# Attention softmax denominators moved from VectorE accumulation to column-tiled TensorE sums in PSUM, with single-bank output and sum accumulators evacuated to SBUF

A Trainium2 kernel in raw Bass for eight cores, reviewed for correctness before it was run.

## The reference

~~~python
import jax, jax.numpy as jnp
from jax import lax
import numpy as np
D_MODEL = 1024
BATCH = 8
SEQ = 4096
DEPTH = 1
DEC_BATCH = 2
DEC_SEQ = 8192
PAST_LEN = 128
N_META = 16
N_FOURIER_GROUPS = 4
FOURIER_GROUP_DIM = D_MODEL // 8
FOURIER_DIM = N_FOURIER_GROUPS * FOURIER_GROUP_DIM
N_HEADS = 8
QK_NOPE_DIM = 128
QK_ROPE_DIM = 64
QK_HEAD_DIM = QK_NOPE_DIM + QK_ROPE_DIM
V_HEAD_DIM = 128
Q_LORA_RANK = D_MODEL // 2
KV_LORA_RANK = D_MODEL // 4
ATTN_DIM = N_HEADS * V_HEAD_DIM
D_FF = ((-(-8 * D_MODEL // 3) + 255) // 256) * 256
ROPE_THETA = 10000.0
NORM_EPS = 1e-6
Q_BLOCK = 128
ATTN_SCALE = QK_HEAD_DIM ** -0.5
IN_SPLITS = (
    FOURIER_DIM,
    FOURIER_DIM + Q_LORA_RANK,
    FOURIER_DIM + Q_LORA_RANK + KV_LORA_RANK,
    FOURIER_DIM + Q_LORA_RANK + KV_LORA_RANK + QK_ROPE_DIM,
    FOURIER_DIM + Q_LORA_RANK + KV_LORA_RANK + QK_ROPE_DIM + D_MODEL,
)
IN_PROJ_DIM = IN_SPLITS[-1] + D_MODEL
kernel_name = "fnet_mla_gated_hybrid_encoder"
def _rmsnorm(x, g):
    xf = x.astype(jnp.float32)
    y = xf * lax.rsqrt(jnp.mean(xf * xf, axis=-1, keepdims=True) + NORM_EPS)
    return (y * g.astype(jnp.float32)).astype(x.dtype)
def _rope_tables(length):
    inv = 1.0 / (ROPE_THETA ** (jnp.arange(0, QK_ROPE_DIM, 2, dtype=jnp.float32) / QK_ROPE_DIM))
    ang = jnp.arange(length, dtype=jnp.float32)[:, None] * inv[None, :]
    return jnp.cos(ang), jnp.sin(ang)
def _apply_rope(x, cos, sin):
    xf = x.astype(jnp.float32)
    x1, x2 = jnp.split(xf, 2, axis=-1)
    c = cos[None, :, None, :]
    s = sin[None, :, None, :]
    return jnp.concatenate([x1 * c - x2 * s, x2 * c + x1 * s], axis=-1).astype(x.dtype)
def _attend(q, k, v):
    s = jnp.einsum("bthd,blhd->bhtl", q, k).astype(jnp.float32) * ATTN_SCALE
    p = jax.nn.softmax(s, axis=-1)
    return jnp.einsum("bhtl,blhd->bthd", p.astype(v.dtype), v)
def _fourier_mixer(u):
    b, l, _ = u.shape
    ug = u.astype(jnp.float32).reshape(b, l, N_FOURIER_GROUPS, FOURIER_GROUP_DIM)
    yf = jnp.fft.fft2(ug, axes=(1, 3), norm="ortho").real
    return yf.reshape(b, l, FOURIER_DIM).astype(u.dtype)
def _mla_mixer(c_q, c_kv, k_r, cos, sin, q_norm_g, kv_norm_g, w_uq, w_ukv):
    b, l, _ = c_q.shape
    q = (_rmsnorm(c_q, q_norm_g) @ w_uq).reshape(b, l, N_HEADS, QK_HEAD_DIM)
    q_nope, q_rope = jnp.split(q, [QK_NOPE_DIM], axis=-1)
    kv = (_rmsnorm(c_kv, kv_norm_g) @ w_ukv).reshape(b, l, N_HEADS, QK_NOPE_DIM + V_HEAD_DIM)
    k_nope, v = jnp.split(kv, [QK_NOPE_DIM], axis=-1)
    k_rope = _apply_rope(k_r[:, :, None, :], cos, sin)
    q = jnp.concatenate([q_nope, _apply_rope(q_rope, cos, sin)], axis=-1)
    k = jnp.concatenate([k_nope, jnp.broadcast_to(k_rope, (b, l, N_HEADS, QK_ROPE_DIM))], axis=-1)
    meta_out = _attend(q[:, :N_META], k, v)
    s_real = l - N_META
    nb = s_real // Q_BLOCK
    qb = q[:, N_META:].reshape(b, nb, Q_BLOCK, N_HEADS, QK_HEAD_DIM).transpose(1, 0, 2, 3, 4)
    ob = lax.map(lambda qq: _attend(qq, k, v), qb)
    real_out = ob.transpose(1, 0, 2, 3, 4).reshape(b, s_real, ATTN_DIM)
    return jnp.concatenate([meta_out.reshape(b, N_META, ATTN_DIM), real_out], axis=1)
def _layer(x, cos, sin, norm1_g, w_in, q_norm_g, kv_norm_g, w_uq, w_ukv, w_fourier_out,
           w_attn_out, w_o, norm2_g, w_ffn_gate, w_ffn_up, w_ffn_down):
    h = _rmsnorm(x, norm1_g)
    z = h @ w_in
    u_f, c_q, c_kv, k_r, g_a, g_b = jnp.split(z, list(IN_SPLITS), axis=-1)
    y_a = _fourier_mixer(u_f) @ w_fourier_out
    y_b = _mla_mixer(c_q, c_kv, k_r, cos, sin, q_norm_g, kv_norm_g, w_uq, w_ukv) @ w_attn_out
    merged = jax.nn.sigmoid(g_a) * y_a + jax.nn.sigmoid(g_b) * y_b
    x = x + merged @ w_o
    h2 = _rmsnorm(x, norm2_g)
    return x + (jax.nn.silu(h2 @ w_ffn_gate) * (h2 @ w_ffn_up)) @ w_ffn_down
def _trunk(x, meta_tokens, norm1_g, w_in, q_norm_g, kv_norm_g, w_uq, w_ukv, w_fourier_out,
           w_attn_out, w_o, norm2_g, w_ffn_gate, w_ffn_up, w_ffn_down, final_norm_g):
    b = x.shape[0]
    meta = jnp.broadcast_to(meta_tokens.astype(x.dtype)[None], (b, N_META, D_MODEL))
    h = jnp.concatenate([meta, x], axis=1)
    cos, sin = _rope_tables(h.shape[1])
    for i in range(DEPTH):
        h = _layer(h, cos, sin, norm1_g[i], w_in[i], q_norm_g[i], kv_norm_g[i], w_uq[i], w_ukv[i],
                   w_fourier_out[i], w_attn_out[i], w_o[i], norm2_g[i], w_ffn_gate[i],
                   w_ffn_up[i], w_ffn_down[i])
    h = _rmsnorm(h, final_norm_g)
    return h[:, N_META:]
def setup_inputs(seed: int = 0) -> dict:
    key = jax.random.key(seed)
    ks = jax.random.split(key, 20)
    def w(k, shape, fan_in):
        return jax.random.normal(k, shape, jnp.float32) * (fan_in ** -0.5)
    def g(k, shape):
        return 1.0 + 0.02 * jax.random.normal(k, shape, jnp.float32)
    return {
        "x_prompt": jax.random.normal(ks[0], (BATCH, SEQ, D_MODEL), jnp.float32),
        "x_sample": jax.random.normal(ks[1], (DEC_BATCH, DEC_SEQ, D_MODEL), jnp.float32),
        "meta_tokens": jax.random.normal(ks[2], (N_META, D_MODEL), jnp.float32),
        "norm1_g": g(ks[3], (DEPTH, D_MODEL)),
        "w_in": w(ks[4], (DEPTH, D_MODEL, IN_PROJ_DIM), D_MODEL),
        "q_norm_g": g(ks[5], (DEPTH, Q_LORA_RANK)),
        "kv_norm_g": g(ks[6], (DEPTH, KV_LORA_RANK)),
        "w_uq": w(ks[7], (DEPTH, Q_LORA_RANK, N_HEADS * QK_HEAD_DIM), Q_LORA_RANK),
        "w_ukv": w(ks[8], (DEPTH, KV_LORA_RANK, N_HEADS * (QK_NOPE_DIM + V_HEAD_DIM)), KV_LORA_RANK),
        "w_fourier_out": w(ks[9], (DEPTH, FOURIER_DIM, D_MODEL), FOURIER_DIM),
        "w_attn_out": w(ks[10], (DEPTH, ATTN_DIM, D_MODEL), ATTN_DIM),
        "w_o": w(ks[11], (DEPTH, D_MODEL, D_MODEL), D_MODEL),
        "norm2_g": g(ks[12], (DEPTH, D_MODEL)),
        "w_ffn_gate": w(ks[13], (DEPTH, D_MODEL, D_FF), D_MODEL),
        "w_ffn_up": w(ks[14], (DEPTH, D_MODEL, D_FF), D_MODEL),
        "w_ffn_down": w(ks[15], (DEPTH, D_FF, D_MODEL), D_FF),
        "final_norm_g": g(ks[16], (D_MODEL,)),
    }
def reference(x_prompt, x_sample, meta_tokens, norm1_g, w_in, q_norm_g, kv_norm_g, w_uq, w_ukv,
              w_fourier_out, w_attn_out, w_o, norm2_g, w_ffn_gate, w_ffn_up, w_ffn_down,
              final_norm_g):
    y_prompt = _trunk(x_prompt, meta_tokens, norm1_g, w_in, q_norm_g, kv_norm_g, w_uq, w_ukv,
                      w_fourier_out, w_attn_out, w_o, norm2_g, w_ffn_gate, w_ffn_up, w_ffn_down,
                      final_norm_g)
    y_sample = _trunk(x_sample, meta_tokens, norm1_g, w_in, q_norm_g, kv_norm_g, w_uq, w_ukv,
                      w_fourier_out, w_attn_out, w_o, norm2_g, w_ffn_gate, w_ffn_up, w_ffn_down,
                      final_norm_g)
    return (y_prompt, y_sample)
~~~

## The kernel before

This version passed the check below.

Parts that the change does not touch are left out, as marked.

~~~python
import contextlib
import numpy as np
import ml_dtypes
import concourse.bass as bass
import concourse.mybir as mybir
from concourse.bass_utils import run_bass_kernel_spmd
F32 = mybir.dt.float32
BF16 = mybir.dt.bfloat16
AF = mybir.ActivationFunctionType
ALU = mybir.AluOpType
D = 1024
NM = 16
DFF = 2816
EPS = 1e-6
SCALE = 192 ** -0.5
LA, LB = 4112, 8208
DEBUG = False
STOP = None
KLIM = None
SMALL_TABS = False
POOL_EW = "dve"
POOL_AT = "dve"
class Buf:
    __slots__ = ("name", "writer", "readers", "excl")
    def __init__(self, name="", excl=False):
        self.name = name
        self.writer = None
        self.readers = []
        self.excl = excl
class Op:
    __slots__ = ("eng", "fn", "deps", "need_inc", "val", "is_dma", "dsem", "dval")
    def __init__(self, eng, fn, is_dma=False):
        self.eng = eng
        self.fn = fn
# ... lines 35 to 40 left out
ENGS = ("pe", "act", "dve", "pool", "sp")
class Prog:
    def __init__(self, nc, n_dma_sems=48):
# ... lines 44 to 51 left out
        self.final_dmas = []
    def buf(self, name="", excl=False):
        b = Buf(name, excl)
        self.all_bufs.append(b)
# ... lines 56 to 65 left out
    def _flat(x):
# ... lines 67 to 72 left out
        return out
    def op(self, eng, fn, reads=(), writes=(), dma=False):
        o = Op(eng, fn, is_dma=dma)
        reads = self._flat(reads)
# ... lines 77 to 102 left out
        return o
    def dma(self, eng, out_ap, in_ap, reads=(), writes=(), final=False):
        o = self.op(eng, lambda e: e.dma_start(out=out_ap, in_=in_ap), reads, writes, dma=True)
        if final:
# ... lines 107 to 130 left out
    def emit(self):
# ... lines 132 to 147 left out
        with contextlib.ExitStack() as st:
            esem = {e: st.enter_context(nc.semaphore("s_" + e)) for e in ENGS}
            dsem = [st.enter_context(nc.semaphore("d%d" % k)) for k in range(self.n_dma_sems)]
# ... lines 151 to 186 left out
class Rot:
    def __init__(self, P, aps, excl=False):
        self.items = [(ap, P.buf("", excl)) for ap in aps]
        self.i = 0
# ... lines 191 to 211 left out
GEOM = {"A": job_geom(LA), "B": job_geom(LB)}
NGROUPS = {"A": 1, "B": 1}
QN = {"A": 4096, "B": 2048}
GBASE = {"A": 0, "B": 2}
def build_program():
    nc = bass.Bass("TRN2", target_bir_lowering=False)
    P = Prog(nc)
    def din(name, shape, dt=F32):
        return nc.dram_tensor(name, shape, dt, kind="ExternalInput").ap()
    def dscr(name, shape, dt=BF16):
        kind = "ExternalOutput" if DEBUG else "Internal"
        return nc.dram_tensor(name, shape, dt, kind=kind).ap()
# ... lines 224 to 249 left out
    yA = nc.dram_tensor("yA", [4096, D], F32, kind="ExternalOutput").ap()
    yB = nc.dram_tensor("yB", [2048, D], F32, kind="ExternalOutput").ap()
# ... lines 252 to 266 left out
    def sb(name):
        if name not in scr_bufs:
            scr_bufs[name] = P.buf(name)
        return scr_bufs[name]
    def MM(out, lhsT, rhs, start, stop, reads, writes):
        P.op("pe", lambda e: e.matmul(out, lhsT=lhsT, rhs=rhs, start=start, stop=stop), reads, writes)
    def TR(out, in_, ident, reads, writes):
        P.op("pe", lambda e: e.transpose(out=out, in_=in_, identity=ident), reads, writes)
    def ACT(out, in_, func, reads, writes, scale=1.0, bias=0.0, accum_out=None):
        if accum_out is None:
            P.op("act", lambda e: e.activation(out=out, in_=in_, func=func, scale=scale, bias=bias), reads, writes)
        else:
            P.op("act", lambda e: e.activation(out=out, in_=in_, func=func, scale=scale, bias=bias,
                                               accum_out=accum_out), reads, writes)
    def ACTS(out, in_, func, scale_ap, reads, writes):
        P.op("act", lambda e: e.activation(out=out, in_=in_, func=func, scale=scale_ap), reads, writes)
    def COPY(eng, out, in_, reads, writes):
        if eng == "act":
            P.op("act", lambda e: e.copy(out=out, in_=in_), reads, writes)
        else:
            P.op(eng, lambda e: e.tensor_copy(out=out, in_=in_), reads, writes)
    def TT(eng, out, in0, in1, op, reads, writes):
        P.op(eng, lambda e: e.tensor_tensor(out=out, in0=in0, in1=in1, op=op), reads, writes)
    def RECIP(out, in_, reads, writes):
        P.op("dve", lambda e: e.reciprocal(out=out, in_=in_), reads, writes)
    def TSMUL(out, in0, sc, reads, writes):
        P.op("dve", lambda e: e.tensor_scalar_mul(out=out, in0=in0, scalar1=sc), reads, writes)
    evac_ctr = [0]
    def EVAC(out, in_, reads, writes, pref=None):
        evac_ctr[0] += 1
        COPY(pref or ("act" if evac_ctr[0] % 2 else "dve"), out, in_, reads, writes)
    def sbuf(st, name, shape, dt):
        return st.enter_context(nc.sbuf_tensor(name, shape, dt)).ap()
    def psum(st, name, shape, dt=F32):
        return st.enter_context(nc.psum_tensor(name, shape, dt)).ap()
# ... lines 302 to 305 left out
    def load_w(st, scr, R, C, name, nsplit=1):
        t = sbuf(st, nm(name), [128, R // 128, C], BF16)
        src = scr.rearrange("(c p) n -> p c n", p=128)
        nch = R // 128
        bl = []
        for c0 in range(nch):
            b = P.buf(name)
            P.dma("sp", t[:, c0, :], src[:, c0, :], writes=[b])
            bl.append(b)
        return t, bl
    with contextlib.ExitStack() as gst:
        ident = sbuf(gst, "ident", [128, 128], BF16)
        identf = sbuf(gst, "identf", [128, 128], F32)
        ones_bf = sbuf(gst, "ones_bf", [128, 128], BF16)
        ones32 = sbuf(gst, "ones32", [128, 128], F32)
        c128 = sbuf(gst, "c128s", [128, 384], BF16)
        cb = P.buf("const")
        P.op("pool", lambda e: e.memset(identf, 0.0), writes=[cb])
        P.op("pool", lambda e: e.affine_select(out=identf, in_=identf, pattern=[[-1, 128]],
                                               compare_op=ALU.not_equal, fill=1.0, base=0,
                                               channel_multiplier=1), reads=[cb], writes=[cb])
        P.op("dve", lambda e: e.tensor_copy(out=ident, in_=identf), reads=[cb], writes=[cb])
        P.op("pool", lambda e: e.memset(ones32, 1.0), writes=[cb])
        P.op("dve", lambda e: e.tensor_copy(out=ones_bf, in_=ones32), reads=[cb], writes=[cb])
        P.dma("sp", c128, c128_d, writes=[cb])
        class NT:
            def __init__(self, st, nx, ncol=512, npt=2):
                self.xs = Rot(P, [sbuf(st, nm("x"), [128, D], F32) for _ in range(nx)])
                self.stt = Rot(P, [sbuf(st, nm("st"), [128, 2], F32) for _ in range(12)])
                self.xn = Rot(P, [sbuf(st, nm("xn"), [128, D], BF16) for _ in range(4)])
                self.junk = sbuf(st, nm("junk"), [128, D], BF16)
                self.junkb = P.buf()
                self.pT = Rot(P, [psum(st, nm("pT"), [128, 8, 128], BF16) for _ in range(npt)], True)
                self.hTa = [sbuf(st, nm("hT"), [128, 8, ncol], BF16) for _ in range(2)]
                self.hTbs = [[P.buf() for _ in range(4)] for _ in range(2)]
                self.hi = 0
            def prep(self, tiles):
                stg = []
                for ti, (src, r) in enumerate(tiles):
                    x, xb = self.xs.next()
                    P.dma("sp", x[0:r, :], src, writes=[xb])
                    s, sbf = self.stt.next()
                    ACT(self.junk[0:r, :], x[0:r, :], AF.Square, [xb], [self.junkb, sbf], accum_out=s[0:r, 0:1])
                    ACT(s[0:r, 1:2], s[0:r, 0:1], AF.Sqrt, [sbf], [sbf], scale=1.0 / D, bias=EPS)
                    stg.append([x, xb, r, s, sbf, None, None])
                for e_ in stg:
                    x, xb, r, s, sbf = e_[0:5]
                    xn, xnb = self.xn.next()
                    RECIP(s[0:r, 1:2], s[0:r, 1:2], [sbf], [sbf])
# ... lines 355 to 357 left out
            def finish(self, stg):
# ... lines 359 to 361 left out
                xl = []
                for ti, (x, xb, r, s, sbf, xn, xnb) in enumerate(stg):
                    pT, pTb = self.pT.next()
                    for c in range(8):
                        TR(pT[:, c, 0:r], xn[0:r, c * 128:(c + 1) * 128], ident[0:r, 0:r], [xnb, cb], [pTb])
                    EVAC(hT[:, :, col:col + r], pT[:, :, 0:r], [pTb], [hTb[ti]])
                    xl.append((x, xb, r))
# ... lines 369 to 373 left out
        for name, gd, n in (("g1", g1_d, 8), ("gq", gq_d, 4), ("gkv", gkv_d, 2), ("g2", g2_d, 8)):
            t = sbuf(gst, name + "_sb", [128, n], F32)
            b = P.buf(name)
            P.dma("sp", t, gd, writes=[b])
            gains[name] = (t, b)
        wctr = [0]
        def conv_chunk(stage, obuf, engs, stq, dst, src, rc, pieces, gain, d_lo, d_hi):
# ... lines 381 to 385 left out
            for (d0, s0, w) in pieces:
# ... lines 387 to 390 left out
                if gain is None:
                    COPY(eng, o_ap, i_ap, [stb], [obb])
                else:
                    gt, gb = gains[gain]
# ... lines 395 to 422 left out
        BGW = 704
# ... lines 424 to 439 left out
        for job in ("A", "B"):
            G = GEOM[job]
            L, n_full, nb = G["L"], G["n_full"], G["nb"]
            nst = n_full + 1
            with contextlib.ExitStack() as jst:
                ckvT = sbuf(jst, nm("ckvT"), [128, 2, L], BF16)
                kropeT = sbuf(jst, nm("kropeT"), [128, L], BF16)
                krzb = P.buf()
                P.op("dve", lambda e, t=kropeT: e.memset(t, 0.0), writes=[krzb])
                ckvb = [P.buf() for _ in range(nst)]
                krb = [P.buf() for _ in range(nst)]
                with contextlib.ExitStack() as abst:
                    AB = sbuf(abst, nm("AB"), [128, nb, 1024], BF16)
# ... lines 453 to 539 left out
                    if STOP == "K" + job:
                        dA = nc.dram_tensor("dbg_AB", [128, nb, 1024], BF16, kind="ExternalOutput").ap()
                        dC = nc.dram_tensor("dbg_ckv", [128, 2, L], BF16, kind="ExternalOutput").ap()
                        dK = nc.dram_tensor("dbg_kr", [128, L], BF16, kind="ExternalOutput").ap()
# ... lines 544 to 550 left out
                    with contextlib.ExitStack() as st:
# ... lines 552 to 558 left out
                        else:
                            FT0 = sbuf(st, nm("FT0"), [128, 4, 2048], BF16)
                            FT0b = P.buf()
                            FT1b = P.buf()
                            fdst = lambda g, j: (FT0[:, g, j * 512:(j + 1) * 512], FT0b)
                            mdst = lambda g, j: (FT0[:, g, 1024 + j * 512:1024 + (j + 1) * 512], FT1b)
                            sdst = lambda g: (FT0[:, g, 2048 - Ns:2048], FT1b)
                        tabs = Rot(P, [sbuf(st, nm("tab"), [128, 4, 1024], BF16) for _ in range(3)])
                        tsm = sbuf(st, nm("tsm"), [128, nb, 2 * Ns], BF16)
                        tsmb = P.buf()
                        P.dma("sp", tsm, tabs_small[job].rearrange("b p n -> p b n"), writes=[tsmb])
                        p1R = Rot(P, [sbuf(st, nm("p1sb"), [128, 512], F32) for _ in range(2)])
                        fps = psum(st, nm("fps"), [128, 8, 512])
                        fpb = [P.buf("", True) for _ in range(8)]
                        for j in range(nfc):
                            for s4 in range(0, 2 * n_full + 1, 4):
# ... lines 575 to 590 left out
                            for g in range(4):
                                p1, p1b = p1R.next()
                                COPY("act", p1, fps[:, g, :], [fpb[g]], [p1b])
                                d_ap, d_b = fdst(g, j)
                                TT("dve", d_ap, fps[:, 4 + g, :], p1, ALU.add, [fpb[4 + g], p1b], [d_b])
                                d_ap, d_b = mdst(g, j)
                                TT("dve", d_ap, p1, fps[:, 4 + g, :], ALU.subtract, [fpb[4 + g], p1b], [d_b])
                        for g in range(4):
                            reg = fps[:, 0, g * Ns:(g + 1) * Ns]
                            for blk in range(nb):
                                m = 9 if blk == nb - 1 else 128
                                MM(reg, AB[0:m, blk, g * 128:(g + 1) * 128], tsm[0:m, blk, 0:Ns],
                                   blk == 0, False, [ABb[blk][0], tsmb], [fpb[0]])
                                MM(reg, AB[0:m, blk, 512 + g * 128:512 + (g + 1) * 128], tsm[0:m, blk, Ns:2 * Ns],
                                   False, blk == nb - 1, [ABb[blk][1], tsmb], [fpb[0]])
                        for g in range(4):
                            d_ap, d_b = sdst(g)
                            COPY("act", d_ap, fps[:, 0, g * Ns:(g + 1) * Ns], [fpb[0]], [d_b])
                        if job == "A":
                            P.dma("sp", FTs[0], FT0, reads=[FT0b])
# ... lines 611 to 617 left out
                for gi in range(NGROUPS[job]):
                    gg = GBASE[job] + gi
                    QQ = QN[job]
                    nqc = QQ // 512
                    with contextlib.ExitStack() as gst2:
                        cqT = sbuf(gst2, nm("cqT"), [128, 4, QQ], BF16)
                        cqb = [P.buf() for _ in range(nqc)]
                        with contextlib.ExitStack() as st:
                            nt = NT(st, 5, 512, 4)
                            wq, wqb = load_w(st, s_wq, D, 512, "wq")
                            mm = Rot(P, [psum(st, nm("mm"), [128, 512]) for _ in range(4)], True)
                            sqr = Rot(P, [sbuf(st, nm("sq"), [128, 4, 512], BF16) for _ in range(2)])
                            crr = Rot(P, [sbuf(st, nm("cr"), [128, 4, 512], F32) for _ in range(2)])
# ... lines 631 to 634 left out
                            pre = nt.prep(qtiles(0))
                            for qc in range(nqc):
                                hT, hTb, n, _ = nt.finish(pre)
                                if qc + 1 < nqc:
                                    pre = nt.prep(qtiles(qc + 1))
                                sq, sqb = sqr.next()
                                cr, crb = crr.next()
                                for c4 in range(4):
# ... lines 643 to 646 left out
                                    ACT(sq[:, c4, :], ps, AF.Square, [psb], [sqb])
                                    COPY("dve", cr[:, c4, :], ps, [psb], [crb])
                                ps, psb = mm.next()
                                for c4 in range(4):
                                    MM(ps, ones_bf, sq[:, c4, :], c4 == 0, c4 == 3, [sqb, cb], [psb])
                                R, Rb = Rr.next()
                                ACT(R, ps, AF.Sqrt, [psb], [Rb], scale=1.0 / 512, bias=EPS)
                                RECIP(R, R, [Rb], [Rb])
                                for c4 in range(4):
                                    TT("dve", cqT[:, c4, qc * 512:(qc + 1) * 512], cr[:, c4, :], R, ALU.mult,
                                       [crb, Rb], [cqb[qc]])
                        P.barrier()
                        if STOP == "Q" + job:
                            dQ = nc.dram_tensor("dbg_cq", [128, 4, QQ], BF16, kind="ExternalOutput").ap()
                            P.dma("sp", dQ, cqT, final=True)
                            P.emit()
                            return nc
                        with contextlib.ExitStack() as st:
                            wuq, wuqb = load_w(st, s_wuq, 512, 2048, "wuq")
                            wukv, wukvb = load_w(st, s_wukv, 256, 2048, "wukv")
                            aoR = Rot(P, [sbuf(st, nm("ao"), [128, 512], BF16) for _ in range(4)])
                            nkv = 2 if job == "A" else 1
                            nkt = 4 * n_full + 1
                            KhR = Rot(P, [sbuf(st, nm("Kh"), [128, L], BF16) for _ in range(nkv)])
                            VhR = Rot(P, [sbuf(st, nm("Vh"), [128, nkt, 128], BF16) for _ in range(nkv)])
                            rq = sbuf(st, nm("rq"), [64, 2, QQ], F32)
                            rqb = P.buf()
                            P.dma("sp", rq, ropeq[job][:, :, 0:QQ].rearrange("a p n -> p a n"),
                                  writes=[rqb])
                            SR = Rot(P, [psum(st, nm("S"), [128, 2, 512]) for _ in range(2)], True)
                            poR = Rot(P, [psum(st, nm("po"), [128, 512]) for _ in range(2)], True)
                            mm = Rot(P, [psum(st, nm("mm"), [128, 512]) for _ in range(2)], True)
                            PTR = Rot(P, [sbuf(st, nm("PT"), [128, 2, 512], BF16) for _ in range(4)])
                            qnR = Rot(P, [sbuf(st, nm("qn"), [128, 512], BF16) for _ in range(2)])
                            qrR = Rot(P, [sbuf(st, nm("qr"), [128, 512], BF16) for _ in range(2)])
                            for (qr_, qrb_) in qrR.items:
                                P.op("dve", lambda e, t=qr_: e.memset(t, 0.0), writes=[qrb_])
                            t12 = Rot(P, [sbuf(st, nm("t12"), [64, 2, 512], F32) for _ in range(2)])
                            accR = Rot(P, [sbuf(st, nm("acc"), [128, 2, 512], F32) for _ in range(2)])
                            recR = Rot(P, [sbuf(st, nm("rec"), [128, 512], F32) for _ in range(2)])
                            def kvproj(h):
                                Kh, Khb = KhR.next()
                                Vh, Vhb = VhR.next()
                                for s in range(nst):
                                    n = 16 if s == n_full else 512
                                    r0 = 512 * s
                                    ps, psb = mm.next()
                                    for c in range(2):
                                        MM(ps[:, 0:n], wukv[:, c, h * 256:h * 256 + 128], ckvT[:, c, r0:r0 + n],
                                           c == 0, c == 1, [ckvb[s], wukvb[c]], [psb])
                                    EVAC(Kh[:, r0:r0 + n], ps[:, 0:n], [psb], [Khb], "act")
                                    ps, psb = mm.next()
                                    if s == n_full:
                                        for c in range(2):
                                            MM(ps[0:16, 0:128], ckvT[:, c, r0:r0 + 16],
                                               wukv[:, c, h * 256 + 128:h * 256 + 256], c == 0, c == 1,
                                               [ckvb[s], wukvb[c]], [psb])
                                        EVAC(Vh[0:16, 4 * n_full, :], ps[0:16, 0:128], [psb], [Vhb], "dve" if nkv == 1 else "act")
                                    else:
                                        for t in range(4):
                                            for c in range(2):
                                                MM(ps[:, t * 128:(t + 1) * 128],
                                                   ckvT[:, c, r0 + t * 128:r0 + (t + 1) * 128],
                                                   wukv[:, c, h * 256 + 128:h * 256 + 256], c == 0, c == 1,
                                                   [ckvb[s], wukvb[c]], [psb])
                                        EVAC(Vh[:, 4 * s:4 * s + 4, :], ps.rearrange("p (t d) -> p t d", t=4),
                                             [psb], [Vhb], "dve" if nkv == 1 else "act")
                                return Kh, Khb, Vh, Vhb
                            def qproj(h, qc):
                                q0 = qc * 512
                                ps, psb = mm.next()
                                for c in range(4):
                                    MM(ps, wuq[:, c, h * 256:h * 256 + 128], cqT[:, c, q0:q0 + 512],
                                       c == 0, c == 3, [cqb[qc], wuqb[c]], [psb])
                                qn, qnb = qnR.next()
                                COPY("act", qn, ps, [psb], [qnb])
                                tt, ttb = t12.next()
                                for j in range(2):
                                    ps, psb = mm.next()
                                    for c in range(4):
                                        MM(ps[0:64, :], wuq[:, c, h * 256 + 128 + 64 * j:h * 256 + 192 + 64 * j],
                                           cqT[:, c, q0:q0 + 512], c == 0, c == 3, [cqb[qc], wuqb[c]], [psb])
                                    TT("dve", tt[:, j, :], ps[0:64, :], rq[:, j, q0:q0 + 512], ALU.mult,
                                       [psb, rqb], [ttb])
                                qr, qrb = qrR.next()
                                TT(POOL_EW, qr[0:64, :], tt[:, 0, :], tt[:, 1, :], ALU.add, [ttb], [qrb])
                                return qn, qnb, qr, qrb
                            nfull_kb = 4 * n_full
                            npairs = nfull_kb // 2 + 1
                            def emit_S(i, Kh, Khb, qn, qnb, qr, qrb):
                                S, Sb = SR.next()
                                if i == npairs - 1:
                                    k0 = nfull_kb * 128
                                    MM(S[0:16, 0, :], Kh[:, k0:k0 + 16], qn, True, False, [Khb, qnb], [Sb])
                                    MM(S[0:16, 0, :], kropeT[:, k0:k0 + 16], qr, False, True, [krb[n_full], qrb], [Sb])
                                else:
                                    for j in range(2):
                                        k0 = (2 * i + j) * 128
                                        MM(S[:, j, :], Kh[:, k0:k0 + 128], qn, True, False, [Khb, qnb], [Sb])
                                        MM(S[:, j, :], kropeT[:, k0:k0 + 128], qr, False, True, [krb[k0 // 512], qrb], [Sb])
                                return S, Sb
                            def emit_exp(i, S, Sb, acc, accb):
                                PT, PTb = PTR.next()
                                if i == npairs - 1:
                                    ACT(PT[0:16, 0, :], S[0:16, 0, :], AF.Exp, [Sb], [PTb], scale=SCALE)
                                    TT("dve", acc[0:16, 0, :], acc[0:16, 0, :], PT[0:16, 0, :], ALU.add, [accb, PTb], [accb])
                                else:
                                    ACT(PT, S, AF.Exp, [Sb], [PTb], scale=SCALE)
                                    if i == 0:
                                        COPY("dve", acc, PT, [PTb], [accb])
                                    else:
                                        TT("dve", acc, acc, PT, ALU.add, [accb, PTb], [accb])
                                return PT, PTb
                            def emit_pv(i, PT, PTb, Vh, Vhb, po, pob):
                                kp = 2 * i
                                if i == npairs - 1:
                                    MM(po, Vh[0:16, kp, :], PT[0:16, 0, :], False, True, [Vhb, PTb], [pob])
                                else:
                                    for j in range(2):
                                        MM(po, Vh[:, kp + j, :], PT[:, j, :], (kp + j) == 0, False, [Vhb, PTb], [pob])
                            def finalize(h, qc, po, pob, acc, accb):
                                q0 = qc * 512
                                ps, psb = mm.next()
                                MM(ps, ones32, acc[:, 0, :], True, False, [accb, cb], [psb])
                                MM(ps, ones32, acc[:, 1, :], False, True, [accb, cb], [psb])
                                rec, recb = recR.next()
                                RECIP(rec, ps, [psb], [recb])
                                ao, aob = aoR.next()
                                TT("dve", ao, po, rec, ALU.mult, [pob, recb], [aob])
                                ggq = GBASE[job] + qc // 4
                                P.dma("sp", ATs[ggq, :, h, (qc % 4) * 512:(qc % 4 + 1) * 512], ao, reads=[aob])
                            if job == "A" and bg_tasks:
                                bstage = Rot(P, [sbuf(st, nm("bst"), [128, BGW], F32) for _ in range(4)])
                                bobuf = Rot(P, [sbuf(st, nm("bob"), [128, BGW], BF16) for _ in range(4)])
                            its = [(h, qc) for h in range(8) for qc in range(nqc)]
                            kv = {0: kvproj(0)}
                            q_next = qproj(0, 0)
                            pending = None
                            for idx, (h, qc) in enumerate(its):
                                qn, qnb, qr, qrb = q_next
                                Kh, Khb, Vh, Vhb = kv[h]
                                acc, accb = accR.next()
                                po, pob = poR.next()
                                nxt = its[idx + 1] if idx + 1 < len(its) else None
                                S_next = emit_S(0, Kh, Khb, qn, qnb, qr, qrb)
                                for i in range(npairs):
                                    S, Sb = S_next
                                    if i + 1 < npairs:
                                        S_next = emit_S(i + 1, Kh, Khb, qn, qnb, qr, qrb)
                                    if i == 1 and pending is not None:
                                        finalize(*pending)
                                        pending = None
                                    if i == 3 and nxt is not None:
                                        if nxt[0] != h and nkv == 2:
                                            kv[nxt[0]] = kvproj(nxt[0])
                                        q_next = qproj(nxt[0], nxt[1])
                                    PTcur = emit_exp(i, S, Sb, acc, accb)
                                    if i >= 1:
                                        emit_pv(i - 1, PTprev[0], PTprev[1], Vh, Vhb, po, pob)
                                    PTprev = PTcur
                                    if job == "A" and bg_tasks and i in (5, 9, 13):
                                        conv_chunk(bstage, bobuf, ("act",), "sp", *bg_tasks.pop(0))
                                emit_pv(npairs - 1, PTprev[0], PTprev[1], Vh, Vhb, po, pob)
                                pending = (h, qc, po, pob, acc, accb)
                                if nxt is not None and nxt[0] != h and nkv == 1:
                                    kv[nxt[0]] = kvproj(nxt[0])
                            finalize(*pending)
                        P.barrier()
                        if STOP == "At" + job:
                            P.emit()
                            return nc
        if bg_tasks:
            with contextlib.ExitStack() as st:
                stage = Rot(P, [sbuf(st, nm("wst"), [128, BGW], F32) for _ in range(3)])
                obuf = Rot(P, [sbuf(st, nm("wob"), [128, BGW], BF16) for _ in range(3)])
                while bg_tasks:
                    conv_chunk(stage, obuf, ("act", "dve"), "act", *bg_tasks.pop(0))
            P.barrier()
        with contextlib.ExitStack() as st:
            nt = NT(st, 8, 512, 4)
            wgt, wgtb = load_w(st, s_wgt, D, 2048, "wgt", 2)
            wfo, wfob = load_w(st, s_wfo, 512, D, "wfo")
            wao, waob = load_w(st, s_wao, D, D, "wao")
            wo, wob = load_w(st, s_wo, D, D, "wo")
            mm = Rot(P, [psum(st, nm("mm"), [128, 512]) for _ in range(4)], True)
            FTc = Rot(P, [sbuf(st, nm("FTc"), [128, 4, 512], BF16) for _ in range(2)])
            ATc = Rot(P, [sbuf(st, nm("ATc"), [128, 8, 512], BF16) for _ in range(2)])
            sgR = Rot(P, [sbuf(st, nm("sg"), [128, 2, 512], BF16) for _ in range(2)])
# ... lines 835 to 845 left out
            for gg in range(3):
                for qc in range(4):
                    hT, hTb, n, xl = nt.finish(pre)
                    if gg * 4 + qc + 1 < 12:
                        pre = nt.prep(t1tiles(gg * 4 + qc + 1))
                    for (d_, s_, b_) in pend:
                        P.dma("sp", d_, s_, reads=[b_])
                    pend = []
                    ft, ftb = FTc.next()
                    P.dma("sp", ft, FTs[gg, :, :, qc * 512:(qc + 1) * 512], writes=[ftb])
                    at, atb = ATc.next()
                    P.dma("sp", at, ATs[gg, :, :, qc * 512:(qc + 1) * 512], writes=[atb])
                    mT, mTb = mTR.next()
                    for j in range(8):
# ... lines 860 to 868 left out
                        for c in range(4):
                            MM(ps, wfo[:, c, j * 128:(j + 1) * 128], ft[:, c, :], c == 0, c == 3, [ftb, wfob[c]], [psb])
                        TT("dve", tab_[:, 0, :], ps, sg[:, 0, :], ALU.mult, [psb, sgb], [tabb])
                        ps, psb = mm.next()
                        for c in range(8):
                            MM(ps, wao[:, c, j * 128:(j + 1) * 128], at[:, c, :], c == 0, c == 7, [atb, waob[c]], [psb])
                        TT("dve", tab_[:, 1, :], ps, sg[:, 1, :], ALU.mult, [psb, sgb], [tabb])
                        TT(POOL_EW, mT[:, j, :], tab_[:, 0, :], tab_[:, 1, :], ALU.add, [tabb], [mTb])
                    for t in range(4):
                        x1, x1b = x1R.next()
                        x, xb, _r = xl[t]
                        for hh in range(2):
                            ps, psb = mm.next()
                            for c in range(8):
                                MM(ps, mT[:, c, t * 128:(t + 1) * 128], wo[:, c, hh * 512:(hh + 1) * 512],
                                   c == 0, c == 7, [mTb, wob[c]], [psb])
                            TT("dve", x1[:, hh * 512:(hh + 1) * 512], ps, x[:, hh * 512:(hh + 1) * 512], ALU.add,
                               [psb, xb], [x1b])
                        row = gg * 2048 + qc * 512 + t * 128
                        pend.append((x1s[row:row + 128, :], x1, x1b))
            for (d_, s_, b_) in pend:
# ... lines 890 to 894 left out
        TC = 256
        with contextlib.ExitStack() as st:
# ... lines 897 to 900 left out
            gfin = sbuf(st, "gfin_sb", [128, D], F32)
            gfb = P.buf()
            P.dma("sp", gfin, gfin_d, writes=[gfb])
            mm = Rot(P, [psum(st, nm("mm"), [128, 512]) for _ in range(6)], True)
            aTR = Rot(P, [sbuf(st, nm("aT"), [128, 22, TC], BF16)])
            slR = Rot(P, [sbuf(st, nm("sl"), [128, TC], F32) for _ in range(2)])
# ... lines 907 to 909 left out
            junk2 = sbuf(st, nm("junk2"), [128, D], BF16)
            junk2b = P.buf()
            def STT(out, in0, sc, in1, reads, writes):
                P.op("dve", lambda e: e.scalar_tensor_tensor(out=out, in0=in0, scalar=sc, in1=in1,
                                                             op0=ALU.mult, op1=ALU.mult), reads, writes)
            nt2 = TC // 128
            def t2tiles(ci_):
# ... lines 917 to 919 left out
            for ci in range(nch2):
# ... lines 921 to 924 left out
                for (d_, s_, b_) in pend:
                    P.dma("sp", d_, s_, reads=[b_], final=True)
                pend = []
                aT, aTb = aTR.next()
# ... lines 929 to 962 left out
    return nc
def _rope_tab(pos):
    inv = (1.0 / (10000.0 ** (np.arange(0, 64, 2, dtype=np.float32) / np.float32(64)))).astype(np.float32)
    ang = pos.astype(np.float32)[:, None] * inv[None, :]
# ... lines 967 to 971 left out
def _dft_tab(G, qpos, chunk=512):
    L = G["L"]
# ... lines 974 to 1003 left out
_CACHE = {}
def _consts():
# ... lines 1006 to 1011 left out
    GA, GB = GEOM["A"], GEOM["B"]
# ... lines 1013 to 1024 left out
def kernel(x_prompt, x_sample, meta_tokens, norm1_g, w_in, q_norm_g, kv_norm_g, w_uq, w_ukv,
# ... lines 1026 to 1028 left out
    C = _consts()
# ... lines 1030 to 1072 left out
~~~

## The change

The change takes the running softmax-denominator addition off VectorE. For every two pairs of key blocks, four ones-matmuls of 32 columns each add the exponentials into the four 32-partition quadrants of one PSUM bank `sm`. At the end of a query chunk `po` and `sm` are copied to SBUF, and one fp32 matmul with `ones32` holding 1/32 adds the four quadrants and broadcasts the total. The freed VectorE time should let the exponentials and the PV matmuls run closer together.

~~~diff
--- before.py
+++ after.py
@@ -326,8 +326,9 @@
                                                channel_multiplier=1), reads=[cb], writes=[cb])
         P.op("dve", lambda e: e.tensor_copy(out=ident, in_=identf), reads=[cb], writes=[cb])
         P.op("pool", lambda e: e.memset(ones32, 1.0), writes=[cb])
         P.op("dve", lambda e: e.tensor_copy(out=ones_bf, in_=ones32), reads=[cb], writes=[cb])
+        P.op("pool", lambda e: e.memset(ones32, 1.0 / 32.0), reads=[cb], writes=[cb])
         P.dma("sp", c128, c128_d, writes=[cb])
         class NT:
             def __init__(self, st, nx, ncol=512, npt=2):
                 self.xs = Rot(P, [sbuf(st, nm("x"), [128, D], F32) for _ in range(nx)])
@@ -673,17 +674,19 @@
                             rqb = P.buf()
                             P.dma("sp", rq, ropeq[job][:, :, 0:QQ].rearrange("a p n -> p a n"),
                                   writes=[rqb])
                             SR = Rot(P, [psum(st, nm("S"), [128, 2, 512]) for _ in range(2)], True)
-                            poR = Rot(P, [psum(st, nm("po"), [128, 512]) for _ in range(2)], True)
+                            po, pob = psum(st, nm("po"), [128, 512]), P.buf("", True)
+                            sm, smb = psum(st, nm("sm"), [128, 512]), P.buf("", True)
+                            posR = Rot(P, [sbuf(st, nm("pos"), [128, 512], F32) for _ in range(2)])
+                            smsR = Rot(P, [sbuf(st, nm("sms"), [128, 512], F32) for _ in range(2)])
                             mm = Rot(P, [psum(st, nm("mm"), [128, 512]) for _ in range(2)], True)
                             PTR = Rot(P, [sbuf(st, nm("PT"), [128, 2, 512], BF16) for _ in range(4)])
                             qnR = Rot(P, [sbuf(st, nm("qn"), [128, 512], BF16) for _ in range(2)])
                             qrR = Rot(P, [sbuf(st, nm("qr"), [128, 512], BF16) for _ in range(2)])
                             for (qr_, qrb_) in qrR.items:
                                 P.op("dve", lambda e, t=qr_: e.memset(t, 0.0), writes=[qrb_])
                             t12 = Rot(P, [sbuf(st, nm("t12"), [64, 2, 512], F32) for _ in range(2)])
-                            accR = Rot(P, [sbuf(st, nm("acc"), [128, 2, 512], F32) for _ in range(2)])
                             recR = Rot(P, [sbuf(st, nm("rec"), [128, 512], F32) for _ in range(2)])
                             def kvproj(h):
                                 Kh, Khb = KhR.next()
                                 Vh, Vhb = VhR.next()
@@ -744,36 +747,44 @@
                                         k0 = (2 * i + j) * 128
                                         MM(S[:, j, :], Kh[:, k0:k0 + 128], qn, True, False, [Khb, qnb], [Sb])
                                         MM(S[:, j, :], kropeT[:, k0:k0 + 128], qr, False, True, [krb[k0 // 512], qrb], [Sb])
                                 return S, Sb
-                            def emit_exp(i, S, Sb, acc, accb):
+                            def emit_exp(i, S, Sb):
                                 PT, PTb = PTR.next()
                                 if i == npairs - 1:
                                     ACT(PT[0:16, 0, :], S[0:16, 0, :], AF.Exp, [Sb], [PTb], scale=SCALE)
-                                    TT("dve", acc[0:16, 0, :], acc[0:16, 0, :], PT[0:16, 0, :], ALU.add, [accb, PTb], [accb])
                                 else:
                                     ACT(PT, S, AF.Exp, [Sb], [PTb], scale=SCALE)
-                                    if i == 0:
-                                        COPY("dve", acc, PT, [PTb], [accb])
-                                    else:
-                                        TT("dve", acc, acc, PT, ALU.add, [accb, PTb], [accb])
                                 return PT, PTb
-                            def emit_pv(i, PT, PTb, Vh, Vhb, po, pob):
+                            def emit_sums(i, pts):
+                                last = npairs - 2
+                                for u, (PT, PTb) in enumerate(pts):
+                                    for j in range(2):
+                                        g = 2 * u + j
+                                        MM(sm[32 * g:32 * g + 32, :], ones_bf[:, 0:32], PT[:, j, :],
+                                           i == 1, i == last and g > 0, [PTb, cb], [smb])
+                            def emit_pv(i, PT, PTb, Vh, Vhb):
                                 kp = 2 * i
                                 if i == npairs - 1:
                                     MM(po, Vh[0:16, kp, :], PT[0:16, 0, :], False, True, [Vhb, PTb], [pob])
+                                    MM(sm[0:32, :], ones_bf[0:16, 0:32], PT[0:16, 0, :], False, True, [PTb, cb], [smb])
                                 else:
                                     for j in range(2):
                                         MM(po, Vh[:, kp + j, :], PT[:, j, :], (kp + j) == 0, False, [Vhb, PTb], [pob])
-                            def finalize(h, qc, po, pob, acc, accb):
+                            def evacuate():
+                                pos, posb = posR.next()
+                                COPY("dve", pos, po, [pob], [posb])
+                                sms, smsb = smsR.next()
+                                COPY("dve", sms, sm, [smb], [smsb])
+                                return pos, posb, sms, smsb
+                            def finalize(h, qc, pos, posb, sms, smsb):
                                 q0 = qc * 512
                                 ps, psb = mm.next()
-                                MM(ps, ones32, acc[:, 0, :], True, False, [accb, cb], [psb])
-                                MM(ps, ones32, acc[:, 1, :], False, True, [accb, cb], [psb])
+                                MM(ps, ones32, sms, True, True, [smsb, cb], [psb])
                                 rec, recb = recR.next()
                                 RECIP(rec, ps, [psb], [recb])
                                 ao, aob = aoR.next()
-                                TT("dve", ao, po, rec, ALU.mult, [pob, recb], [aob])
+                                TT("dve", ao, pos, rec, ALU.mult, [posb, recb], [aob])
                                 ggq = GBASE[job] + qc // 4
                                 P.dma("sp", ATs[ggq, :, h, (qc % 4) * 512:(qc % 4 + 1) * 512], ao, reads=[aob])
                             if job == "A" and bg_tasks:
                                 bstage = Rot(P, [sbuf(st, nm("bst"), [128, BGW], F32) for _ in range(4)])
@@ -784,10 +795,9 @@
                             pending = None
                             for idx, (h, qc) in enumerate(its):
                                 qn, qnb, qr, qrb = q_next
                                 Kh, Khb, Vh, Vhb = kv[h]
-                                acc, accb = accR.next()
-                                po, pob = poR.next()
+                                PTprev = None
                                 nxt = its[idx + 1] if idx + 1 < len(its) else None
                                 S_next = emit_S(0, Kh, Khb, qn, qnb, qr, qrb)
                                 for i in range(npairs):
                                     S, Sb = S_next
@@ -799,16 +809,18 @@
                                     if i == 3 and nxt is not None:
                                         if nxt[0] != h and nkv == 2:
                                             kv[nxt[0]] = kvproj(nxt[0])
                                         q_next = qproj(nxt[0], nxt[1])
-                                    PTcur = emit_exp(i, S, Sb, acc, accb)
+                                    PTcur = emit_exp(i, S, Sb)
                                     if i >= 1:
-                                        emit_pv(i - 1, PTprev[0], PTprev[1], Vh, Vhb, po, pob)
-                                    PTprev = PTcur
+                                        emit_pv(i - 1, PTprev[0], PTprev[1], Vh, Vhb)
+                                        if i % 2 == 0:
+                                            emit_sums(i - 1, (PTprev2, PTprev))
+                                    PTprev2, PTprev = PTprev, PTcur
                                     if job == "A" and bg_tasks and i in (5, 9, 13):
                                         conv_chunk(bstage, bobuf, ("act",), "sp", *bg_tasks.pop(0))
-                                emit_pv(npairs - 1, PTprev[0], PTprev[1], Vh, Vhb, po, pob)
-                                pending = (h, qc, po, pob, acc, accb)
+                                emit_pv(npairs - 1, PTprev[0], PTprev[1], Vh, Vhb)
+                                pending = (h, qc) + evacuate()
                                 if nxt is not None and nxt[0] != h and nkv == 1:
                                     kv[nxt[0]] = kvproj(nxt[0])
                             finalize(*pending)
                         P.barrier()
~~~

## The check

The check is the build for the chip, then a run in the instruction-level simulator with its race detector on. The run must end, and the outputs must be finite and agree with the reference within bounds. The ways it can end:

A. it passes
B. a data race: two accesses to the same memory (SBUF, PSUM or DRAM) that nothing orders, a PSUM bank conflict among them
C. a semaphore race: a wait that different increments can meet, or an increment or clear that is not ordered with a wait and can change what the wait sees
D. deadlock or hang: instructions wait on each other for ever, whether the build finds the cycle, the simulator stops, or the run times out
E. NaN or inf turns up in an output or on the way
F. wrong values: finite, but they differ from the reference by more than the check allows
G. a read of memory that was never written or still holds another tile's data, or an access out of bounds
H. the build refuses the kernel: no space, an operand or instruction that the hardware rules do not allow, or a check of the builder such as low-precision accumulation
I. the chip stops the program with an error

## The review, before the run

**Legality of the four column tiles.** `MM(sm[32 * g:32 * g + 32, :], ones_bf[:, 0:32], PT[:, j, :], ...)` has K=128, M=32, N=512, bf16 inputs and an fp32 output of exactly one bank. For g=0..3 the output starts at partitions 0, 32, 64 and 96. The Trainium skill's TensorE page lists 0/32/64/96 as column positions, taken from the output's start partition. `MM` passes no explicit position, so the builder must derive (0, 96) itself. The code shown never uses a matmul operand at 96, so no earlier passing line proves this. It deserves the least trust.

**PSUM flags.** Four groups are open at once in one bank. The skill's PSUM page says a first matmul clears the written bits of the bank only in the quadrants it writes. Each group owns one whole quadrant, so the four starts do not clear each other. If a checker treated the whole bank as one region, three groups would lose their first contribution. The tail matmul `MM(sm[0:32, :], ones_bf[0:16, 0:32], ..., False, True, ...)` adds to quadrant 0, which is why `i == last and g > 0` leaves g=0 open.

**Trip counts.**
- Job A: n_full=8, 32 full blocks, npairs=17. Sums are issued at i=2,4,...,16, as `emit_sums(1), (3), ..., (15)`. Each takes pairs (i-2, i-1), so pairs 0..15 are counted once. `last`=15 is reached, and the 16-key pair 16 goes through the tail.
- Job B: n_full=16, npairs=33. The calls are 1..31 and `last`=31.
- Start fires only at argument 1, once per quadrant. Both npairs are odd, so no pair is missed.

**First trip.** `PTprev = None` is set per chunk. `PTprev2` is first used at i=2, when it holds PT0, so no stale tile is read.

**Reuse of PT.** `PTR` has 4 slots. At trip i the sums read tiles i-2 and i-1, while tile i is a third slot. The slot of i-2 is next written by the exponential of trip i+2. The sums list `PTb` as read, so that write waits for them.

**Single `po` and `sm`.** `evacuate()` reads both on VectorE through `pob` and `smb`. The next chunk's `emit_pv(0)` lists `pob` as written and its `emit_sums(1)` lists `smb`, so both wait for the copies. VectorE's copy waits for the last PE writer, and matmuls complete in program order. The cost is a PE stall at the chunk boundary. Dependencies point only backwards in recorded order, so no cycle arises.

**`posR`, `smsR`.** Each has two slots. `finalize` for a chunk is recorded at i==1 of the next chunk, before the next `evacuate()`. The pending tuple has six members, as `finalize` expects.

**Space.** PSUM: S takes 4 banks, `po` 1, `sm` 1, `mm` 2, total 8, as before. SBUF: `acc` gave up 8 KiB per partition; `pos` and `sms` take 8 KiB.

**Constants.** `ones_bf` is copied from `ones32` while it holds 1.0. The second memset reads and writes `cb`, so it follows that copy, and the `c128` DMA follows it. The only visible user of `ones32` is `finalize`. A use in the omitted lines would now be scaled by 1/32; the visible Q norm uses `ones_bf`.

**Numerics.** Each quadrant repeats its sum over 32 partitions. Summing 128 partitions times 1/32 gives s0+s1+s2+s3 exactly once. 1/32 is exact, and the sums use the same bf16 exponentials as the PV product, accumulated in fp32.

**Uninitialised reads.** All 128×512 words of `sm` are written before the copy. The tail reads only `PT[0:16, 0, :]`, which its exponential wrote.

The logic closes everywhere. The remaining doubt is the builder's acceptance of the partition-96 output, followed by how the simulator scopes a start.

Chances: A 54%, B 2%, C 1%, D 2%, E 1%, F 7%, G 2%, H 30%, I 1%.

Forecast: A

## The result

The version passed the check. It also gave the right result on a Trainium2 chip.

## Which parts matter

Each of these was run through the same check:

- the change without its part at lines 330 to 330 (from `P.dma("sp", c128, c128_d, writes=[cb])`) of the kernel before: gave wrong values ("output 0 (8, 4096, 1024): relative error 3.472e-02 (under 2e-2 is asked for); farthest at (2, 1045, 851): 1.2938096523284912 for 1.5088201761245728 / output 1 (2, 8192, 1024): relative error 3.321e-02 (under 2e-2 is asked for); farthest at (1, 6641, 956): 0.1069643571972847 for 0.29359862208366394")

## Why

The check passed, so the builder accepted all four output positions, 96 included, and the run ended without a reported race or unwritten read. The omitted-part run tests only the 1/32 constant; the other points rest on the code.

**The factor of 32.** `ones_bf[:, 0:32]` writes each quadrant's key sum into 32 identical rows of `sm`. `MM(ps, ones32, sms, True, True, ...)` then adds all 128 rows, so every sum is counted 32 times. The second memset, `e.memset(ones32, 1.0 / 32.0)`, cancels this exactly.

The run without that memset gave relative errors of 3.472e-02 and 3.321e-02, over 2e-2. This fits: the denominator is 32 times too large, so `ao` is 32 times too small.

The position of the memset matters too. It comes after `e.tensor_copy(out=ones_bf, in_=ones32)` and shares `cb` with it. Placed before that copy, it would scale `ones_bf` as well, and with it the Q norm sum and the key sums (not run).

**Four open groups in one bank.** The Trainium skill's PSUM page says that a starting matmul clears written bits only in the quadrants it writes. Slices `32 * g:32 * g + 32` own one quadrant each, so the four starts at `i == 1` leave one another alone. Two groups inside one quadrant would break this (not run).

**The count.** npairs is 17 for job A and 33 for job B. `if i % 2 == 0` fires at i=2 to 16 and i=2 to 32, with first arguments 1 to 15 and 1 to 31. Each call takes two whole pairs, so pairs 0 to 15 or 0 to 31 are counted once. The last pair, 16 keys, goes through the tail matmul into `sm[0:32, :]`. An even npairs would leave one full pair out of `sm` (not run).

**The right pair of tiles.** `PTprev2, PTprev = PTprev, PTcur` comes after the sums, so they read the tiles of trips i-2 and i-1. `PTR` has four slots. The slot of i-2 is next written at trip i+2, and the sums list `PTb` as read. Leaving `PTb` out would drop that listed dependency; the exponential of trip i+2 would still wait for its own scores, which are recorded on TensorE after those sums (not run).

**Single accumulators.** `evacuate()` reads `po` and `sm` under `pob` and `smb`. The next chunk's matmuls list the same buffers as written and are recorded after the copies. The former two-slot `poR` let `finalize` read `po` during the next chunk. That read is recorded before the next chunk's `emit_pv(0)`, so with one `po` that matmul would have to wait for the final multiplication in `finalize`; with `pos` it waits for the copy instead (not run).

**What is not settled.** The bound is loose for this part. Shrinking attention to 1/32 costs only about 3.4e-2. If the error grows roughly in proportion, a denominator some 10% wrong adds only a few times 1e-3. If a start cleared the whole bank, three of the four first contributions would be lost: 3 of 32 full blocks in job A, 3 of 64 in job B. An error of that size in the denominator could pass. The pass therefore does not by itself prove the exact key count; the trip count does. The bodies of `P.op` and the effect of the `excl` flag are left out above, so the ordering is inferred from the lists of buffers and the passing race detector.

## On a chip

The result says that the version also gave the right result on a Trainium2 chip, so the four column positions and the quadrant-wise starts ran there. The tolerance and number of those runs are not shown. The skill's PSUM page warns that a collision raises an error and that cleared written bits give wrong sums silently, so the chip run still rests on the same buffer ordering and on a comparison that is loose for the denominator.

## The review in hindsight

The forecast was right. Two steps decided it. One worked out the trips, npairs 17 and 33 with first arguments 1 to 15 and 1 to 31 plus the tail. The other was the numerics step: "Each quadrant repeats its sum over 32 partitions", cancelled by 1/32. The run without the second memset confirms that this factor is needed.

The start scope was judged correctly from the skill's PSUM page. One step stopped short: "three groups would lose their first contribution". It was not carried on to numbers. Three blocks of 32 or of 64 shift the denominator by about 9% or 5%, which is small against an output in which attention is only one term. The review treated that case as part of its wrong-values risk without asking whether the check would notice.

The 30% for a refusal at partition 96 was high. The skill's TensorE page allows 96 and reports measured 16-tile packing, which uses every column position. That describes the chip and not this builder, so some doubt was fair, as the review said.

## What to carry to other kernels

When a reduction is spread over PSUM quadrants by a ones-matmul, count how many identical rows each quadrant holds and check that the final cross-partition matmul divides by exactly that number. Keep concurrent accumulation groups in one bank that each begin with their own start in separate 32-partition quadrants, as the PSUM page requires on trn2. Use a run with a part left out to judge how sensitive the check is: here attention 32 times too small gave only about 3.4e-2 against a 2e-2 bound, so small denominator errors need a proof by counting.
